# A change to a kernel

A Trainium2 kernel in raw Bass. Each change is traced through the code before it is run; then its result is given, and at the end why.

## The inputs

From the reference program:

~~~python
D_MODEL = 1024
BATCH = 1
SEQ = 512
DEPTH = 1
HEAD_DIM = 64
N_FOX_HEADS = 8
N_SB_HEADS = 8
FOX_WIDTH = N_FOX_HEADS * HEAD_DIM
SB_WIDTH = N_SB_HEADS * HEAD_DIM
N_GROUPS = 4
EXPERTS_PER_GROUP = 4
N_EXPERTS = N_GROUPS * EXPERTS_PER_GROUP
TOP_K_EXPERTS = 2
D_FF_EXPERT = D_MODEL // 2
Q_BLOCK = 128
RMS_EPS = 1e-6
N_MOD = 6
IN_SPLITS = (
    FOX_WIDTH, 2 * FOX_WIDTH, 3 * FOX_WIDTH,
    3 * FOX_WIDTH + N_FOX_HEADS,
    3 * FOX_WIDTH + N_FOX_HEADS + SB_WIDTH,
    3 * FOX_WIDTH + N_FOX_HEADS + 2 * SB_WIDTH,
    3 * FOX_WIDTH + N_FOX_HEADS + 3 * SB_WIDTH,
    3 * FOX_WIDTH + N_FOX_HEADS + 3 * SB_WIDTH + D_MODEL,
)
N_IN = 3 * FOX_WIDTH + N_FOX_HEADS + 3 * SB_WIDTH + 2 * D_MODEL
DEPTH_2 = 2
N_A_LAYERS = (DEPTH_2 + 1) // 2
N_C_LAYERS = DEPTH_2 // 2
D_FF = 4 * D_MODEL
EPS = 1e-6
NEG = -1e30
CONV_WIDTH = D_MODEL // 2
CONV_GROUPS = 8
CONV_K = 3
MLA_HEADS = 8
MLA_NOPE = 64
MLA_ROPE = 32
MLA_V = 64
MLA_KV_RANK = 256
ROPE_THETA = 10000.0
def setup_inputs(seed=0):
    out = dict(first_inputs(seed))
    for name, value in second_inputs(seed + 1).items():
        if name != "x":
            out[name + "_2"] = value
    return out
def setup_inputs(seed=0):
    import zlib
    import numpy as np
    out = dict(_drawn_inputs(seed))
    spreads = {}
    factors = {'norm1_g': 5.952,
     'b_forget': 6.237,
     'norm2_g': 3.916,
     'router_group_b': 7.004,
     'router_expert_b': 8.0,
     'a_q_norm_2': 8.0,
     'a_kv_norm_2': 5.044,
     'c_cmp_pe_k_2': 8.0}
    for name, (base, spread) in spreads.items():
        noise = np.random.default_rng([zlib.crc32(name.encode()), seed]).standard_normal(out[name].shape)
        drawn = base * np.exp(spread * noise) if base else spread * noise
        out[name] = jnp.asarray(drawn.astype(out[name].dtype))
    for name, factor in factors.items():
        out[name] = (out[name] * factor).astype(out[name].dtype)
    return out
~~~

## The kernel

This version passes the check below. Parts that the changes do not touch are left out, as marked.

~~~python
import numpy as np
import concourse.bass as bass
from concourse import mybir
F32 = mybir.dt.float32
F32R = mybir.dt.float32r
BF16 = mybir.dt.bfloat16
I32 = mybir.dt.int32
ALU = mybir.AluOpType
ACT = mybir.ActivationFunctionType
AX = mybir.AxisListType
P = 128
D = 1024
T = 512
NT = T // P
ND = D // P
# ... lines 16 to 27 left out
MLA_H, NOPE, ROPE_D = 8, 64, 32
QK_D = NOPE + ROPE_D
# ... lines 30 to 33 left out
FF = 4 * D
# ... lines 35 to 38 left out
for _name, _rows in VECS:
    VEC_AT[_name] = _n
# ... lines 41 to 43 left out
CH = {}
_n = 0
for _name, _rows in [("mod", 24), ("qkv", 12), ("gates", 12), ("wout", 4), ("moe", 96), ("ain", 10),
                     ("qup", 3), ("kvup", 1), ("aout", 4), ("up0", 16), ("down0", 16), ("cin", 10),
                     ("cout", 4), ("up1", 16), ("down1", 16)]:
    CH[_name] = _n
    _n += _rows
GR = {}
_n = 2
for _name, _rows in [("mod", 12), ("qkv", 6), ("gates", 8), ("wout", 2), ("ain", 6),
                     ("qup", 2), ("kvup", 2), ("aout", 2), ("up0", 8), ("down0", 2), ("cin", 6),
                     ("cout", 2), ("up1", 8), ("down1", 2)]:
    GR[_name] = _n
    _n += _rows
GU_AT = [0, 4, 10, 16]
DN_AT = [8, 14, 20, 22]
# ... lines 60 to 67 stand in the diff
AHEAD = 16
def constants():
    f = np.float32
    p = np.arange(P)[:, None]
    j = np.arange(T)[None, :] - (T - P)
    ident = np.eye(P, dtype=f)
    caus = np.where(j <= p, 0.0, MASKED).astype(f)
    dist = np.where(j <= p, p - j, FAR).astype(f)
    strict = np.where(np.arange(P)[None, :] < p, 0.0, MASKED).astype(f)
    tok = np.arange(T).reshape(NT, P).T.astype(f)
    starts = np.arange(NCMP) * CMP_STRIDE
    centre = (starts + (CMP_LEN - 1) / 2.0).astype(f)
# ... lines 80 to 99 left out
def program(nc, a, out, stop=99):
# ... lines 101 to 104 left out
    X = sb("X", [P, NT, D])
    ht_at = nc.sbuf_base
    HT = sb("HT", [P, ND, T])
    HTH = nc.alloc_sbuf_tensor_at("HTH", [P, ND, T], F32R, offset=ht_at)
    HTL = sb("HTL", [P, ND, T], F32R)
# ... lines 110 to 113 left out
    NAT = sb("NAT", [P, NT, D])
# ... lines 115 to 119 left out
    SW = sb("SW", [P, ND, SW_N])
    ROW = sb("ROW", [P, D])
    COLS = sb("COLS", [P, NVEC])
    MCOLS = sb("MCOLS", [P, 48])
    GS = sb("GS", [P, 2, ND])
# ... lines 125 to 139 left out
    mod_dram = nc.dram_tensor("mod_scratch", (1, 6 * D), F32).ap()
    disp = nc.dram_tensor("dispatch_rows", (ROWS + P, D), F32).ap()
    back = nc.dram_tensor("expert_rows", (ROWS, D), F32).ap()
# ... lines 143 to 156 left out
    def part_no(stage, part, turn=0, per_turn=0):
        return SPLIT[stage] + part + turn * per_turn
# ... lines 159 to 187 left out
    o_tp, o_ht = sem("O_transposed"), sem("OT_written")
# ... lines 189 to 191 left out
    x_tp, x_ht, gu_done, silu_done, act_done, a_tp, a_ht, down_done, y_ev = (
        sem(f"moe_{x}") for x in ("rows_transposed", "rows_T", "gate_up", "silu", "act",
                                  "act_transposed", "act_T", "down", "y_copied"))
# ... lines 195 to 205 left out
    ADAB, MODR = BIG[0:1, 0:6 * D], BIG[0:1, 6 * D:12 * D]
    VROWS, MROWS = BIG[0:NVEC, 12 * D:12 * D + P], BIG[0:48, 12 * D + P:12 * D + 2 * P]
    TMPB = BIG[:, 12 * D + 2 * P:12 * D + 3 * P]
# ... lines 209 to 211 left out
    OT, MT, SIG = big(0, ND, T), big(4096, ND, T), big(8192, 8, T)
    GBS = NAT[:, :, T:D]
# ... lines 214 to 222 left out
    YG = big(0, 8, D)
    ZERO = BIG[:, 15360:16384]
    FINAL_ROW = BIG[:, 8192:8192 + D]
    GBT, GCT, HVT, CQ, CKV = big(0, 4, T), big(2048, 4, T), big(4096, 4, T), big(6144, 6, T), big(9216, 2, T)
    YC, QM, KN, KM = GBT, big(2048, MLA_H, T), big(6144, NT, MLA_H, QK_D), big(12288, MLA_H, T)
    KRN, KR2, RT = big(10240, NT, 32), big(10368, NT, 32), big(10496, 3, 512)
    OT2, SQ = big(6144, 4, T), NAT
# ... lines 230 to 233 left out
    KGH, KGL = HTH, HTL
    MN = NAT
    CONV = big(12288, 4, T)
    Q2, KG, VG = big(0, ND, T), [big(4096, 4, T), big(6144, 4, T)], [big(8192, NT, 256), big(9216, NT, 256)]
# ... lines 238 to 241 left out
    H1 = big(0, FF // P, T)
# ... lines 243 to 276 left out
    with block as blk:
        @blk.sync
        def _(sp):
# ... lines 280 to 298 left out
            for g, c0 in enumerate([0, 512, 1024, 1544, 2056, 2568]):
                halves(CH["qkv"] + 2 * g, w_in, c0)
            if stop < 3:
                return
            for half in range(2):
                n = CH["gates"] + 6 * half
# ... lines 305 to 308 left out
            for half in range(2):
                halves(CH["wout"] + 2 * half, a["w_out"][0], half * W)
            if stop < 4:
                return
            with sp.Fori(0, EXPERTS // 4) as i:
                for e in range(4):
# ... lines 315 to 317 left out
                    for m in range(4):
                        w = a["expert_w_gate"] if m < 2 else a["expert_w_up"]
                        load(CH["moe"] + GU_AT[e] + m, expert(w, e, KK * (m % 2), 0), turn=i, per_turn=24)
                    for d in DOWN_AFTER[e]:
                        for half in range(2):
                            load(CH["moe"] + DN_AT[d] + half, expert(a["expert_w_down"], d, 0, half * W),
# ... lines 324 to 338 left out
            for g in range(5):
                halves(CH["ain"] + 2 * g, aw, g * W)
            qup = a["a_w_q_up_2"][0]
            load(CH["qup"], tall(qup, 0, 0))
            load(CH["qup"] + 1, tall(qup, 4, 0, 2), 2)
            load(CH["qup"] + 2, tall(qup, 0, W, 6, 256), 6, 256)
            load(CH["kvup"], tall(a["a_w_kv_up_2"][0], 0, 0, 2, 1024), 2, 1024)
            for half in range(2):
                halves(CH["aout"] + 2 * half, a["a_w_out_2"][0], half * W)
            def mlp(layer):
                w1, w2 = a["mlp_w1_2"][layer], a["mlp_w2_2"][layer]
                with sp.Fori(0, 2) as i:
                    for g in range(4):
                        for h in range(2):
                            load(CH[f"up{layer}"] + 2 * g + h,
                                 w1[h * KK * P:(h + 1) * KK * P, bass.ds(i * (4 * W) + g * W, W)]
                                 .rearrange("(t p) n -> p t n", p=P), turn=i, per_turn=8)
                with sp.Fori(0, 2) as i:
                    for m in range(8):
                        load(CH[f"down{layer}"] + m, w2[m * KK * P:(m + 1) * KK * P, bass.ds(i * W, W)]
# ... lines 359 to 363 left out
            for g in range(5):
                halves(CH["cin"] + 2 * g, cw, g * W)
            for half in range(2):
                halves(CH["cout"] + 2 * half, a["c_w_out_2"][0], half * W)
# ... lines 368 to 373 left out
        NORM_LOW = {name: ND * (n + 1) for n, name in enumerate(["qkv", "ain", "up0", "cin", "up1"])}
# ... lines 375 to 401 left out
        def move_probs(eng, copy, kind, n0, it, U, u, i, b):
# ... lines 403 to 405 left out
            rows = m[0][1]
            src = PB[4 + u % 2][0:rows, 0:len(m) * P]
            copy(PT[0:rows, u % 2, 0:len(m), :], src.rearrange("p (a b) -> p a b", b=P)).then_inc(ev[u % 2], 1)
        def splitter(split, stage, chunks, turn=0, parts_a_turn=0, chunks_a_turn=0):
            done = [0]
            def upto(n):
                while done[0] < min(n, 2 * len(chunks)):
                    q = done[0]
                    split(stage, q, chunks[q // 2], turn, parts_a_turn, chunks_a_turn)
                    done[0] += 1
            return upto
        def chunk_list(stage, count):
            return [CH[stage] + m for m in range(count)]
# ... lines 419 to 426 stand in the diff
            def link(ins):
                ins.then_inc(act_chain, 1)
                chain[0] += 1
                act.wait_ge(act_chain, chain[0])
            def first(dst, src):
                act.dma_start(dst, src).then_inc(loaded, 16)
            def rest(dst, src):
                act.dma_start(dst, src).then_inc(loaded_rest, 16)
            def later(dst, src):
                act.dma_start(dst, src).then_inc(aux_in, 16)
            def gain_row(src):
# ... lines 438 to 440 left out
            for name, rows in VECS:
# ... lines 442 to 444 left out
                first(VROWS[VEC_AT[name]:VEC_AT[name] + rows, :], src.rearrange("a (r p) -> (a r) p", p=P))
# ... lines 446 to 456 left out
            rest(BIG[:, 12 * D + 3 * P:12 * D + 4 * P], a["k_caus"][:, T - P:T])
            rest(COS[:, :, :], a["k_cos"].rearrange("p (a b) -> p a b", a=NT))
            rest(SIN[:, :, :], a["k_sin"].rearrange("p (a b) -> p a b", a=NT))
            for s in range(2):
                act.wait_ge(acc_free[s], GR["qkv"] // 2)
# ... lines 462 to 465 left out
            gain_row(row_on_all(mod_dram[0, 2 * D:3 * D]))
# ... lines 467 to 481 left out
            def affine(gain, shift, split=True):
                for d in range(0, ND, 2):
                    act.wait_ge(n_tp, tps[0] + d + 1)
                    bias = shift[:, d:d + 1] if shift is not None else 0.0
                    if split:
                        nc.scalar.activation(EXACT[d], PB[d][:, :], ACT.Identity, bias=bias, scale=gain[:, d:d + 1])
                        nc.scalar.activation(HTH[:, d, :], PB[d][:, :], ACT.Identity, bias=bias,
                                             scale=gain[:, d:d + 1]).then_inc(norm_high[0], 1)
                        continue
                    nc.scalar.activation(HT[:, d, :], PB[d][:, :], ACT.Identity, bias=bias,
                                         scale=gain[:, d:d + 1]).then_inc(n_ht, 1)
                tps[0] += ND
            def split(stage, q, n, turn, parts_a_turn, chunks_a_turn):
                act.wait_ge(arrived[n % SLOTS], slot_count(n, turn, chunks_a_turn))
# ... lines 496 to 503 stand in the diff
                for b in range(banks):
                    ins = nc.scalar.activation(dst(b), PB[b][:, 0:width], func, scale=scale)
                ins.then_inc(acc_free[0], 1)
            def pair_highs(kind, it, p):
                u0, U = ATT[kind][0], len(units(kind))
                used = AHEAD + u0 + it * U - U + 8 * (p + 1)
                wait_apart(act, qk, used)
                q, k = (QA, KA) if kind == "fox" else (QB, KB)
                for m, src in enumerate((q, k)):
                    at_ = bass.ds(it * 2 + p, 1)
                    ins = nc.scalar.copy(PAIR_H[p][:, m, :], src[:, at_, :].rearrange("p a b -> p (a b)"))
                ins.then_inc(pair_high, 1)
                if kind == "fox":
                    wait_apart(act, scored, used)
                    nc.scalar.copy(GBS[:, 2 * p:2 * p + 2, :], GB[:, bass.ds(it * 4 + 2 * p, 2), :]).then_inc(sums_in, 1)
            def attention(kind):
# ... lines 520 to 522 left out
                with act.Fori(0, turns) as it:
                    n0 = AHEAD + u0 + it * U
                    for s in range(U + lag):
# ... lines 526 to 541 left out
                        if s >= lag:
                            u, h, i, b = us[s - lag]
                            if evac_by_scalar(u, i):
                                move_probs(act, nc.scalar.copy, kind, n0, it, U, u, i, b)
            def heads_T(base, dst, count):
                for d in range(0, count, 2):
                    act.wait_ge(o_tp, base + d + 1)
                    nc.scalar.copy(dst[:, d, :], PB[d][:, :]).then_inc(o_ht, 1)
# ... lines 550 to 552 left out
            g = GR["qkv"]
            upto = splitter(split, "qkv", chunk_list("qkv", 12))
# ... lines 555 to 568 left out
            for h in range(0, NH1, 2):
                act.wait_ge(fg_mm, h + 2)
                nc.scalar.copy(GB[:, h, :], PB[h][:, :])
# ... lines 572 to 576 left out
            meet(act, "act")
            heads_T(0, OT, ND)
            if stop < 3:
                return
            meet(act, "act")
            g = GR["gates"]
            upto = splitter(split, "gates", GATE_CHUNKS)
            for half in range(2):
                for m in range(2):
                    upto(8 * half + 4 * m + 5)
                    act.wait_ge(acc_free[1], (g + 4 * half) // 2)
# ... lines 588 to 593 stand in the diff
            later(RBIAS[:, 4:20], row_on_all(a["router_expert_b"][0]))
            later(FIRSTK, a["k_first"])
            later(BASE, a["k_base"])
            later(TRI, a["k_tri"])
            later(SPK, a["k_spare"])
            gain_row(row_on_all(mod_dram[0, 5 * D:6 * D]))
            stats(X)
            affine(GS[:, 1, :], MCOLS[:, 24:32], split=False)
            act.wait_ge(r_exp_in, 1)
            nc.scalar.activation(RG[:, 1], RG[:, 0], ACT.Exp)
            nc.scalar.activation(RG[:, 9, :, 0:1], RG[:, 8, :, 0:1], ACT.Exp).then_inc(r_exp, 1)
            meet(act, "act")
# ... lines 606 to 616 left out
            def result(E, e, before):
                act.wait_ge(down_done, E + 1)
                act.wait_ge(y_out[e % 2], (before + 1) * 16)
                nc.scalar.copy(YN[e % 2][:, 0:W], PB[5][:, :])
                nc.scalar.copy(YN[e % 2][:, W:D], PB[6][:, :]).then_inc(y_ev, 1)
            expert(0, 0)
            with act.Fori(0, EXPERTS // 4) as it:
                for e in range(4):
                    E = it * 4 + e
# ... lines 626 to 630 left out
            with act.Fori(0, SPARE) as t:
                with act.If(t < n_spare):
                    E = t + EXPERTS
# ... lines 634 to 643 left out
            g = GR["ain"]
            upto = splitter(split, "ain", chunk_list("ain", 10))
# ... lines 646 to 659 left out
            evac(GR["kvup"], lambda b: KVN[:, b, 0:W])
            act.wait_ge(acc_done, GR["kvup"] + 2)
            later(CAUS, a["k_caus"])
            gain_row(row_on_all(a["norm_mix_post_2"][0]))
            for h in range(0, MLA_H, 2):
                act.wait_ge(m_tp, h + 1)
                nc.scalar.mul(QM[0:QK_D, h, :], PB[h][0:QK_D, :], QK_D ** -0.5).then_inc(m_ht, 1)
            for h in range(0, MLA_H, 2):
                act.wait_ge(m_tp, MLA_H + h + 1)
                nc.scalar.copy(KM[0:QK_D, h, :], PB[h][0:QK_D, :]).then_inc(m_ht, 1)
            meet(act, "act")
# ... lines 671 to 677 stand in the diff
                stats(X, fresh=True)
                gain_row(row_on_all(a["norm_mlp_post_2"][layer]))
                v = VEC_AT["norm_mlp_pre_2"] + 8 * layer
                affine(COLS[:, v:v + 8], None)
                g = GR[f"up{layer}"]
                with act.Fori(0, 2) as it:
                    upto = splitter(split, f"up{layer}", chunk_list(f"up{layer}", 8), it, 16, 8)
                    for m in (0, 2):
                        upto(4 * m + 6)
                        wait_apart(act, acc_done, g + m + 1 + it * 4)
                        for b in range(4):
                            dst = H1[:, bass.ds(it * 16 + 4 * m + b, 1), :].rearrange("p a b -> p (a b)")
# ... lines 690 to 692 left out
                        dst = H1[:, bass.ds(it * 16 + 4 * m, 4), :]
# ... lines 694 to 696 left out
                upto = splitter(split, f"down{layer}", chunk_list(f"down{layer}", 16))
                upto(18)
                evac(GR[f"down{layer}"], lambda b: MN[:, b, 0:W])
                upto(32)
                projection_in(GR[f"down{layer}"])
# ... lines 702 to 715 left out
            g = GR["cin"]
            upto = splitter(split, "cin", chunk_list("cin", 10))
            upto(6)
            act.wait_ge(norm_low, NORM_LOW["cin"])
# ... lines 720 to 727 left out
            for j in range(2):
                nc.scalar.copy(KG[1][0:DH, 2 * j, :], PB[j][0:DH, :])
                nc.scalar.copy(KG[1][DH:P, 2 * j + 1, :], PB[j][DH:P, :])
                ins = nc.scalar.copy(VG[1][:, 2 * j:2 * j + 2, :], PB[2 + j][:, :].rearrange("p (a b) -> p a b", a=2))
# ... lines 732 to 740 left out
            for g in range(NSA_G):
                for m in range(2):
                    nc.scalar.copy(KGH[:, 2 * g + m, :], KG[m][:, g, :]).then_inc(kg_high, 1)
# ... lines 744 to 746 left out
                    act.wait_ge(c_mm, 2 + 2 * m + par + 1)
                    nc.scalar.activation(HD[:, m, 2 * par:2 * par + 2, :].rearrange("p a b -> p (a b)"),
                                         PB[2 * m + par][0:DH, 0:2 * NCMP], ACT.Gelu_apprx_tanh,
                                         bias=BC[:, m:m + 1]).then_inc(c_act, 1)
            act.wait_ge(c_dve, 4)
            act.dma_start(KC[DH:P, :, :], KC[0:DH, :, :]).then_inc(c_dup, 16)
            act.wait_ge(c_dup, 80)
            nc.scalar.copy(KCH[:, :, :], KC[:, :, :]).then_inc(kg_high, 1)
            meet(act, "act")
            later(DIST, a["k_dist"])
            meet(act, "act")
# ... lines 758 to 764 stand in the diff
            chain = [0]
            def link(ins):
                ins.then_inc(pool_chain, 1)
                chain[0] += 1
                pool.wait_ge(pool_chain, chain[0])
            nc.gpsimd.memset(ZERO, 0.0).then_inc(zeroed, 1)
            meet(pool, "pool")
            highs = [0]
            def low_parts():
                for d in range(ND):
                    pool.wait_ge(norm_high[d % 2], highs[0] + d // 2 + 1)
                    nc.gpsimd.tensor_tensor(HTL[:, d, :], EXACT[d], HTH[:, d, :].bitcast(F32), ALU.subtract).then_inc(norm_low, 1)
                highs[0] += ND // 2
# ... lines 778 to 801 left out
            def pair_lows(kind, before, q, k):
                with pool.Fori(0, ATT[kind][1]) as it:
                    for p in range(2):
                        wait_apart(pool, pair_high, before + it * 2 + p + 1)
                        for m, src in enumerate((q, k)):
                            ins = nc.gpsimd.tensor_tensor(PAIR_L[p][:, m, :], one(src, it * 2 + p),
                                                          PAIR_H[p][:, m, :].bitcast(F32), ALU.subtract)
# ... lines 809 to 836 left out
            with pool.Fori(0, EXPERTS // 4) as it:
                for e in range(4):
                    E = it * 4 + e
# ... lines 840 to 845 left out
            with pool.Fori(0, SPARE) as t:
                with pool.If(t < n_spare):
                    E = t + EXPERTS
# ... lines 849 to 860 left out
            g = GR["ain"]
# ... lines 862 to 884 left out
            for g in range(NSA_G):
                for m in range(2):
                    pool.wait_ge(kg_high, 2 * g + m + 1)
                    n = 2 * g + m
                    nc.gpsimd.tensor_tensor(KGL[:, n, :], KG[m][:, g, :], KGH[:, n, :].bitcast(F32), ALU.subtract)
            pool.wait_ge(kg_high, 9)
            nc.gpsimd.tensor_tensor(KCL[:, :, :], KC[:, :, :], KCH[:, :, :].bitcast(F32), ALU.subtract)
# ... lines 892 to 895 left out
            with pool.Fori(0, turns) as it:
                nc.gpsimd.tensor_copy(SLS[:, :], SLOPE[:, bass.ds(it * NSA_R, NSA_R)]).then_inc(sls_ready, 1)
                wait_apart(pool, sls_ready, it + 1)
                for r in range(NSA_R):
# ... lines 900 to 905 left out
                    nc.gpsimd.tensor_tensor(QST[r][other, :], q[own, :], QST[r][own, :].bitcast(F32), ALU.subtract).then_inc(q_ready, 1)
# ... lines 907 to 917 left out
        def _(pe):
# ... lines 919 to 924 left out
            def group(g, c, kind, src, chunks=2, turn=0, groups_a_turn=0, chunks_a_turn=0, k_base=0,
                      k_total=None, opens=True, closes=True):
                if opens:
                    await_set(g, turn, groups_a_turn)
                for m in range(chunks):
                    await_chunk(c + m, turn, chunks_a_turn)
                    w = slot(c + m)
                    for b in range(4):
                        for k in range(KK):
                            kk = k_base + m * KK + k
                            if kind == "T":
                                lhs, rhs = w[:, k, b * P:(b + 1) * P], src[:, kk, :]
                            else:
                                lhs, rhs = src[:, kk, b * P:(b + 1) * P], w[:, k, :]
                            ins = pe.matmul(PB[4 * (g % 2) + b][:, :], lhs, rhs,
                                            start=(opens and m == 0 and k == 0),
                                            stop=(closes and m == chunks - 1 and k == KK - 1))
                            if b == 0 and k == 0:
                                begin(ins, c + m)
                if closes:
                    ins.then_inc(acc_done, 1)
# ... lines 946 to 952 left out
            def split_group(g, stage, q0, kind, parts=4, turn=0, groups_a_turn=0, parts_a_turn=0, wait_norm=None):
                await_set(g, turn, groups_a_turn)
                for m in range(parts):
                    q = q0 + m
                    pe.wait_ge(low_ready, part_no(stage, q, turn, parts_a_turn) + 1)
                    w = (WH[:, q % 2], WL[:, q % 2])
                    for b in range(4):
                        for k in range(2):
                            kk = 2 * (q % 2) + k if kind == "D" else 2 * m + k
                            if wait_norm is not None and (b == 0 or m == 0 and k == 0):
                                pe.wait_ge(norm_low, wait_norm - ND + max(kk, b) + 1)
                            for n, ins in enumerate(three(PB[4 * (g % 2) + b][:, :], w, k, (HTH, HTL), kk, kind,
                                                          slice(b * P, (b + 1) * P), m == 0 and k == 0,
                                                          m == parts - 1 and k == 1)):
                                if b == 0 and k == 0 and n == 0:
                                    ins.then_inc(part_begun, 1)
                                if b == 0 and k == 0 and n == 1 and q % 2 == 0:
                                    begin(ins, None)
                ins.then_inc(acc_done, 1)
# ... lines 972 to 994 left out
            rows = [0]
            def rows_to_T():
                for d in range(ND):
                    for i in range(NT):
                        if d == 0:
                            pe.wait_ge(n_xn, rows[0] * NT + i + 1)
                        ins = pe.transpose(PB[d][:, i * P:(i + 1) * P], NAT[:, i, d * P:(d + 1) * P], IDENT[:, :])
                    ins.then_inc(n_tp, 1)
                rows[0] += 1
# ... lines 1004 to 1050 left out
            for m, kind in enumerate("TTNTTN"):
                split_group(GR["qkv"] + m, "qkv", 4 * m, kind, wait_norm=NORM_LOW["qkv"] if m == 0 else None)
# ... lines 1053 to 1055 left out
            for k in range(ND):
                for n, x in enumerate((HTH, HTL)):
                    ins = pe.matmul(PB[0][0:NH1, :], SW[:, k, SW_FA:SW_FA + NH1], x[:, k, :].bitcast(F32),
                                    start=(k == 0 and n == 0), stop=(k == ND - 1 and n == 1))
# ... lines 1060 to 1075 left out
            meet(pe, "pe")
            heads_T(ND)
            pe.wait_ge(o_ht, ND)
            if stop < 3:
                return
            meet(pe, "pe")
            for half in range(2):
                c, g = CH["gates"] + 6 * half, GR["gates"] + 4 * half
                split_group(g, "gates", 8 * half, "T")
                group(g + 1, c + 2, "T", OT, chunks=1)
                split_group(g + 2, "gates", 8 * half + 4, "T")
# ... lines 1087 to 1093 stand in the diff
            for i in range(NT):
                for k in range(ND):
                    ins = pe.matmul(PB[0][:, i * 32:i * 32 + 20], HT[:, k, i * P:(i + 1) * P], SW[:, k, SW_RG:SW_N],
                                    start=(k == 0), stop=(k == ND - 1))
            ins.then_inc(r_mm, 1)
            pe.wait_ge(r_oh, 1)
            for i in range(NT):
                for m in range(i + 1):
                    pe.matmul(PB[1][:, i * EXPERTS:(i + 1) * EXPERTS], TRI if m == i else ONES[:, 0:P], OH[:, 2, m, :],
                              start=(m == 0), stop=(m == i))
            for i in range(NT):
                ins = pe.matmul(PB[2][:, 0:EXPERTS], ONES[:, 0:P], OH[:, 2, i, :], start=(i == 0), stop=(i == NT - 1))
# ... lines 1106 to 1109 left out
            def rows_T(E, e, before):
                pe.wait_ge(xs_in[e % 2], (before + 1) * 16)
                for d in range(ND):
# ... lines 1113 to 1130 left out
            def down(E, e, weights, starts):
# ... lines 1132 to 1141 left out
            with pe.Fori(0, EXPERTS // 4) as it:
                def ring(at):
                    def chunk(m):
                        await_chunk(CH["moe"] + at + m, it, 24)
                        return slot(CH["moe"] + at + m)
                    return chunk
                for e in range(4):
                    gate_up(it * 4 + e, e, ring(GU_AT[e]), True)
                    for n, d in enumerate(DOWN_AFTER[e]):
# ... lines 1151 to 1153 left out
                        down(it * 4 + d, d, ring(DN_AT[d]), True)
# ... lines 1155 to 1157 left out
            with pe.Fori(0, SPARE) as t:
                with pe.If(t < n_spare):
                    E = t + EXPERTS
# ... lines 1161 to 1164 left out
                    down(E, 0, lambda m: SPW[:, 4 + m], False)
# ... lines 1166 to 1169 left out
            for m in range(5):
                split_group(GR["ain"] + m, "ain", 4 * m, "T", wait_norm=NORM_LOW["ain"] if m == 0 else None)
            g = GR["ain"] + 5
            await_set(g)
            for i in range(NT):
                for k in range(ND):
                    for n, x in enumerate((HTH, HTL)):
                        ins = pe.matmul(PB[4][:, i * 32:(i + 1) * 32], x[:, k, i * P:(i + 1) * P].bitcast(F32),
                                        SW[:, k, SW_KR:SW_KR + 32], start=(k == 0 and n == 0), stop=(k == ND - 1 and n == 1))
# ... lines 1179 to 1189 left out
            g, c = GR["qup"], CH["qup"]
# ... lines 1191 to 1211 left out
            g, c = GR["kvup"], CH["kvup"]
# ... lines 1213 to 1229 left out
                        pe.wait_ge(m_ht, MLA_H)
                    for i in range(NT):
                        src = QN[:, i, h * QK_D:(h + 1) * QK_D] if m == 0 else KN[:, i, h, :]
                        ins = pe.transpose(PB[h][0:QK_D, i * P:(i + 1) * P], src, IDENT[:, :])
                    ins.then_inc(m_tp, 1)
            meet(pe, "pe")
            attention("mla", lambda it, h, i, b, nk: [(QS[0:QK_D, h, i * P:(i + 1) * P],
                                                       KM[0:QK_D, bass.ds(it * 2 + h, 1), 0:nk].rearrange("p a b -> p (a b)"))],
                      lambda it, h, b, j, n: KVN[:, j, bass.ds((it * 2 + h) * P + NOPE, DH)],
                      lambda it, h: pe.wait_ge(heads_in, it + NH1 + 1) if h == 0 else None)
            meet(pe, "pe")
# ... lines 1241 to 1249 stand in the diff
                with pe.Fori(0, 2) as it:
                    for m in range(4):
                        split_group(GR[f"up{layer}"] + m, f"up{layer}", 4 * m, "T", turn=it, groups_a_turn=4, parts_a_turn=16)
                meet(pe, "pe")
                for half in range(2):
                    split_group(GR[f"down{layer}"] + half, f"down{layer}", 16 * half, "D", parts=16)
            mlp(0)
            if stop < 7:
                return
            rows_to_T()
            g = GR["cin"]
            for m in range(3):
                split_group(g + m, "cin", 4 * m, "T", wait_norm=NORM_LOW["cin"] if m == 0 else None)
            for m in range(3, 5):
                await_set(g + m)
                bank = 4 * ((g + m) % 2)
                for n in range(4):
                    q = 4 * m + n
                    pe.wait_ge(low_ready, part_no("cin", q) + 1)
                    w = (WH[:, q % 2], WL[:, q % 2])
                    wv = tuple(t[:, :, 256:512] for t in w)
                    for b in range(2 + NT):
                        for k in range(2):
                            kk, ends = 2 * n + k, (n == 0 and k == 0, n == 3 and k == 1)
                            if b < 2:
                                mms = three(PB[bank + b][:, :], w, k, (HTH, HTL), kk, "T", slice(b * P, (b + 1) * P), *ends)
                            else:
                                i = b - 2
                                ends = (ends[0] and i % 2 == 0, ends[1] and i % 2 == 1)
                                mms = three(PB[bank + 2 + i // 2][:, (i % 2) * 256:(i % 2) * 256 + 256], wv, k, (HTH, HTL),
                                            kk, "N", slice(i * P, (i + 1) * P), *ends)
# ... lines 1281 to 1288 left out
            for i in range(NT):
                for k in range(ND):
                    for n, x in enumerate((HTH, HTL)):
                        ins = pe.matmul(PB[bank][:, i * 48:(i + 1) * 48], x[:, k, i * P:(i + 1) * P].bitcast(F32),
                                        SW[:, k, SW_GT:SW_GT + 48], start=(k == 0 and n == 0), stop=(k == ND - 1 and n == 1))
# ... lines 1294 to 1322 left out
                q = QST[h][:, i * P:(i + 1) * P]
                if b == 0:
                    return [(q, one_of(keys_, it, NCMP + 1)) for keys_ in (KCH, KCL)]
                return [(q, one_of(keys_, it * 2 + b - 1, nk)) for keys_ in (KGH, KGL)]
            def one_of(v, n, width):
                return v[:, bass.ds(n, 1), 0:width].rearrange("p a b -> p (a b)")
            def nsa_v(it, h, b, j, n):
                if b == 0:
                    return VCS[:, 0, :]
                return VG[b - 1][:, j, bass.ds(it * DH, DH)]
            attention("nsa", nsa_products, nsa_v, lambda it, h: pe.wait_ge(q_ready, it * NSA_R + h + 1))
            meet(pe, "pe")
# ... lines 1335 to 1341 stand in the diff
            chain = [0]
            def link(ins):
                ins.then_inc(dve_chain, 1)
                chain[0] += 1
                dve.wait_ge(dve_chain, chain[0])
            V = nc.vector
            for s in (scored, normed, ev[0], ev[1]):
                dve.sem_inc(s, AHEAD)
            for s in (acc_free[0], acc_free[1], act_done):
                dve.sem_inc(s, 1)
            V.memset(ONES[:, :], 1.0)
# ... lines 1353 to 1363 left out
            V.tensor_copy(CMB[:, :], BIG[:, 12 * D + 3 * P:12 * D + 4 * P])
# ... lines 1365 to 1369 left out
                                       in1=COLS[:, norm:norm + 8], op0=ALU.add, op1=ALU.mult)
            meet(dve, "dve")
            def stats():
                k = norm_no["dve"]
                norm_no["dve"] += 1
                dve.wait_ge(n_sq, NT * (k + 1))
                V.tensor_scalar(MS, SS, 1.0 / D, EPS, ALU.mult, ALU.add).then_inc(n_ms, 1)
                dve.wait_ge(n_rms, k + 1)
                V.reciprocal(RSTD, RMS).then_inc(n_rstd, 1)
                dve.wait_ge(n_rstd, k + 1)
            tps = [0]
# ... lines 1381 to 1389 stand in the diff
                for i in range(NT):
                    V.tensor_scalar(NAT[:, i, :], X[:, i, :], RSTD[:, i:i + 1], None, ALU.mult).then_inc(n_xn, 1)
                for d in range(1, ND, 2):
                    dve.wait_ge(n_tp, tps[0] + d + 1)
                    for dst in (EXACT[d], HTH[:, d, :]) if split else (HT[:, d, :],):
                        if shift is None:
                            ins = V.tensor_scalar(dst, PB[d][:, :], gain[:, d:d + 1], None, ALU.mult)
                        else:
                            ins = V.tensor_scalar(dst, PB[d][:, :], gain[:, d:d + 1], shift[:, d:d + 1], ALU.mult, ALU.add)
                    ins.then_inc(norm_high[1] if split else n_ht, 1)
                tps[0] += ND
# ... lines 1401 to 1467 left out
            def heads_T(base, dst, count):
                for d in range(1, count, 2):
                    dve.wait_ge(o_tp, base + d + 1)
                    V.tensor_copy(dst[:, d, :], PB[d][:, :]).then_inc(o_ht, 1)
            normed_T(GS[:, 0, :], MCOLS[:, 0:8])
            g = GR["qkv"]
            upto = splitter(split, "qkv", chunk_list("qkv", 12))
# ... lines 1475 to 1499 left out
            heads_T(0, OT, ND)
# ... lines 1501 to 1503 left out
            g = GR["gates"]
            upto = splitter(split, "gates", GATE_CHUNKS)
            for half in range(2):
                for m in range(2):
# ... lines 1508 to 1511 left out
                    for b in range(4):
                        dst = MT[:, 4 * half + b, :]
                        if m == 0:
                            ins = V.tensor_tensor(dst, PB[4 + b][:, :], SIG[:, b, :], ALU.mult)
                        else:
                            ins = V.tensor_tensor(SIG[:, 4 + b, :], PB[4 + b][:, :], SIG[:, 4 + b, :], ALU.mult)
                    ins.then_inc(acc_free[1], 1)
                    if m == 1:
                        dve.wait_ge(acc_free[1], (n + 1) // 2 + 1)
                        for b in range(4):
                            dst = MT[:, 4 * half + b, :]
                            ins = V.tensor_tensor(dst, dst, SIG[:, 4 + b, :], ALU.add)
# ... lines 1524 to 1530 stand in the diff
                for b in range(NT):
                    ins = V.tensor_tensor(SCORE[:, b, :], PB[4 * half + b][:, :], ROW[:, at_], ALU.mult)
                ins.then_inc(acc_free[half], 1)
                dve.wait_ge(acc_free[half], g // 2 + 1)
                for b in range(NT):
                    link(V.tensor_tensor(X[:, b, at_], X[:, b, at_], SCORE[:, b, :], ALU.add))
            meet(dve, "dve")
            normed_T(GS[:, 1, :], MCOLS[:, 24:32], split=False)
            dve.wait_ge(aux_in, AUX["router"])
            dve.wait_ge(r_mm, 1)
            for i in range(NT):
                link(V.tensor_tensor(RL[:, i, :], PB[0][:, i * 32:i * 32 + 20], RBIAS, ALU.add))
            def on4(v):
                return v.unsqueeze(2).broadcast_to([P, NT, 4])
            def pick(vals, diff, key, top, onehot):
                link(V.tensor_reduce(top[:, :, 0], vals, AX.X, ALU.max))
                link(V.tensor_tensor(diff, vals, on4(top[:, :, 0]), ALU.subtract))
# ... lines 1548 to 1560 left out
            V.tensor_tensor(D2[:, :, 0], TOP2[:, :, 0], TOP[:, :, 0], ALU.subtract).then_inc(r_exp_in, 1)
# ... lines 1562 to 1579 left out
            link(V.tensor_tensor(sh, cs, te, ALU.subtract))
            link(V.tensor_scalar(sh, sh, float(P), float(EXPERTS * P - P), ALU.mult, ALU.add))
            link(V.tensor_tensor(sh, sh, BASE, ALU.subtract))
# ... lines 1583 to 1623 left out
            with dve.Fori(0, SPARE) as t:
                with dve.If(t < n_spare):
                    E = t + EXPERTS
# ... lines 1627 to 1646 left out
            g = GR["ain"]
            upto = splitter(split, "ain", chunk_list("ain", 10))
# ... lines 1649 to 1665 left out
            def rope(v, heads, out_):
# ... lines 1667 to 1677 left out
                link(V.tensor_tensor(tmp[0], tmp[0], tmp[1], ALU.subtract))
# ... lines 1679 to 1685 left out
            for k in range(4):
# ... lines 1687 to 1693 left out
                link(V.tensor_tensor(YC[:, k, :], GBT[:, k, :], y, ALU.mult))
            evac(GR["qup"] + 1, lambda b: QN[:, b, W:768], width=256)
            evac(GR["kvup"] + 1, lambda b: KVN[:, b, W:D])
            dve.wait_ge(acc_free[0], GR["qup"] // 2 + 1)
            rope(QN.rearrange("p t (h d) -> p t h d", h=MLA_H), MLA_H, None).then_inc(m_qn, 1)
            for m in range(2):
                for h in range(1, MLA_H, 2):
                    dve.wait_ge(m_tp, m * MLA_H + h + 1)
                    if m == 0:
                        V.tensor_scalar(QM[0:QK_D, h, :], PB[h][0:QK_D, :], QK_D ** -0.5, None, ALU.mult).then_inc(m_ht, 1)
                    else:
                        V.tensor_copy(KM[0:QK_D, h, :], PB[h][0:QK_D, :]).then_inc(m_ht, 1)
            meet(dve, "dve")
            dve.wait_ge(aux_in, AUX["caus"])
            attention("mla", lambda it, h, i, b, nk: CAUS[:, T - P - i * P:T],
# ... lines 1709 to 1714 stand in the diff
                dve.wait_ge(row_in, ROW_NO[row])
                for i in range(NT):
                    link(V.scalar_tensor_tensor(out=MN[:, i, :], in0=MN[:, i, :], scalar=RSTD[:, i:i + 1], in1=ROW[:, :],
                                                op0=ALU.mult, op1=ALU.mult))
                    V.tensor_tensor(X[:, i, :], X[:, i, :], MN[:, i, :], ALU.add).then_inc(x_rows, 1)
            def mlp(layer):
                add_normed(f"post{layer}")
                v = VEC_AT["norm_mlp_pre_2"] + 8 * layer
                normed_T(COLS[:, v:v + 8], None)
                g = GR[f"up{layer}"]
                with dve.Fori(0, 2) as it:
                    upto = splitter(split, f"up{layer}", chunk_list(f"up{layer}", 8), it, 16, 8)
                    for m in (1, 3):
                        upto(4 * m + 6)
                        dve.wait_ge(acc_done, g + m + 1 + it * 4)
                        for b in range(4):
                            dst = H1[:, bass.ds(it * 16 + 4 * m + b, 1), :].rearrange("p a b -> p (a b)")
# ... lines 1732 to 1734 left out
                        dst = H1[:, bass.ds(it * 16 + 4 * m, 4), :]
                        V.tensor_tensor(dst, dst, dst, ALU.mult)
                meet(dve, "dve")
                upto = splitter(split, f"down{layer}", chunk_list(f"down{layer}", 16))
                upto(32)
                evac(GR[f"down{layer}"] + 1, lambda b: MN[:, b, W:D])
# ... lines 1741 to 1745 left out
            g = GR["cin"]
            upto = splitter(split, "cin", chunk_list("cin", 10))
# ... lines 1748 to 1767 left out
            dve.wait_ge(c_mm, 7)
            V.tensor_copy(KC[0:DH, :, 0:NCMP].rearrange("p (b a) n -> p a b n", a=2),
                          PB[7][0:DH, 0:4 * NCMP].rearrange("p (a b n) -> p a b n", a=2, b=2)).then_inc(c_dve, 1)
            dve.wait_ge(c_mm, 8)
            V.tensor_copy(VC[:, :, :].rearrange("p (b a) n -> p a b n", a=2),
                          PB[6][0:NCMP, 0:4 * DH].rearrange("p (a b n) -> p a b n", a=2, b=2)).then_inc(c_dve, 1)
            meet(dve, "dve")
            dve.wait_ge(aux_in, AUX["dist"])
            meet(dve, "dve")
            def nsa_bias_of(it, h, i, b, nk):
                return CBIAS[:, h, i * NCMP:(i + 1) * NCMP] if b == 0 else BIAS[:, h, T - P - i * P:T]
# ... lines 1779 to 1784 stand in the diff
            dve.sem_inc(stored, 1)
        @blk.sync
        def _(sp):
            if stop < 99:
                return
            sp.wait_ge(stored, 1)
            sp.dma_start(out[0].rearrange("(i p) d -> p i d", p=P), X[:, :, :]).then_inc(stored, 16)
            sp.wait_ge(stored, 17)
_INS = ["x", "c", "ada_w", "ada_b", "norm1_g", "w_in", "b_forget", "w_branch_fox", "w_branch_sb", "w_out", "norm2_g",
        "router_group_w", "router_group_b", "router_expert_w", "router_expert_b", "expert_w_gate", "expert_w_up",
        "expert_w_down", "final_g", "norm_mix_pre_2", "norm_mix_post_2", "norm_mlp_pre_2", "norm_mlp_post_2",
        "mlp_w1_2", "mlp_w2_2", "a_w_in_2", "a_conv_w_2", "a_q_norm_2", "a_w_q_up_2", "a_kv_norm_2", "a_w_kv_up_2",
        "a_w_out_2", "c_w_in_2", "c_cmp_pe_k_2", "c_cmp_w1_k_2", "c_cmp_w2_k_2", "c_cmp_pe_v_2", "c_cmp_w1_v_2",
        "c_cmp_w2_v_2", "c_w_out_2"]
def kernel(**inputs):
# ... lines 1800 to 1808 left out
    out = nc.dram_tensor("out", (1, T, D), F32, kind="ExternalOutput").ap()
# ... lines 1810 to 1812 left out
~~~

## The check

Each version is built for the chip and then run in the instruction-level simulator with its race detector on. The run must end, and the outputs must be finite and agree with the reference within bounds. A version can fail by a data race, a semaphore race, a deadlock, NaN or inf, wrong values, a read of memory that it has not written, or a refusal by the build. The simulator fills memory that was never written with NaN and refuses most reads of bytes that still belong to an earlier tile.

## Change 1, to the kernel above

~~~diff
--- before.py
+++ after.py
@@ -60,8 +60,8 @@
 DOWN_AFTER = [[], [0], [1], [2, 3]]
 SPLIT = {}
 _n = 0
-for _name, _chunks in [("qkv", 12), ("gates", 8), ("ain", 10), ("up0", 16), ("down0", 16), ("cin", 10), ("up1", 16),
-                       ("down1", 16)]:
+for _name, _chunks in [("qkv", 12), ("gates", 8), ("wout", 4), ("ain", 10), ("aout", 4), ("up0", 16), ("down0", 16),
+                       ("cin", 10), ("cout", 4), ("up1", 16), ("down1", 16)]:
     SPLIT[_name] = _n
     _n += 2 * _chunks
 FOX0, SB0, MLA0, NSA0 = 0, 32, 64, 96
@@ -419,8 +419,13 @@
         GATE_CHUNKS = [CH["gates"] + m for m in (0, 1, 3, 4, 6, 7, 9, 10)]
         def halves_of(n, q):
             return slot(n)[:, 2 * (q % 2):2 * (q % 2) + 2, :]
-        def h1_part(q):
-            return H1[:, 2 * (q % 16):2 * (q % 16) + 2, :]
+        def tiles_of(v, q):
+            return v[:, 2 * q:2 * q + 2, :]
+        INPUTS = {
+            "wout": lambda q: tiles_of(MT, q % 4), "cout": lambda q: tiles_of(OT, q % 4),
+            "aout": lambda q: tiles_of(YC if q % 4 < 2 else OT2, q % 2),
+            "down0": lambda q: tiles_of(H1, q % 16), "down1": lambda q: tiles_of(H1, q % 16),
+        }
         @blk.scalar
         def _(act):
             chain = [0]
@@ -496,8 +501,8 @@
                 if SPLIT[stage] + q > 1:
                     act.wait_ge(part_begun, part_no(stage, q, turn, parts_a_turn))
                 ins = nc.scalar.copy(WH[:, q % 2], halves_of(n, q))
-                if stage.startswith("down"):
-                    ins = nc.scalar.copy(HTH[:, 2 * (q % 2):2 * (q % 2) + 2, :], h1_part(q))
+                if stage in INPUTS:
+                    ins = nc.scalar.copy(HTH[:, 2 * (q % 2):2 * (q % 2) + 2, :], INPUTS[stage](q))
                 ins.then_inc(high_ready, 1)
             def evac(g, dst, func=ACT.Copy, scale=1.0, banks=4, width=T):
                 act.wait_ge(acc_done, g + 1)
@@ -588,6 +593,8 @@
                     if half:
                         act.wait_ge(half_merged, half)
                     evac(g + 4 * half + 2 * m, lambda b: SIG[:, 4 * m + b, :], ACT.Sigmoid)
+            upto = splitter(split, "wout", chunk_list("wout", 4))
+            upto(8)
             meet(act, "act")
             meet(act, "act")
             later(RBIAS[:, 0:4], row_on_all(a["router_group_b"][0]))
@@ -671,7 +678,11 @@
             attention("mla")
             meet(act, "act")
             heads_T(8, OT2, 4)
+            act.wait_ge(o_ht, ND + 4)
+            upto = splitter(split, "aout", chunk_list("aout", 4))
+            upto(6)
             evac(GR["aout"], lambda b: MN[:, b, 0:W])
+            upto(8)
             def mlp(layer):
                 projection_in(GR["aout" if layer == 0 else "cout"])
                 stats(MN, KVN)
@@ -758,7 +769,11 @@
             attention("nsa")
             meet(act, "act")
             heads_T(12, OT, ND)
+            act.wait_ge(o_ht, 2 * ND + 4)
+            upto = splitter(split, "cout", chunk_list("cout", 4))
+            upto(6)
             evac(GR["cout"], lambda b: MN[:, b, 0:W])
+            upto(8)
             mlp(1)
         @blk.gpsimd
         def _(pool):
@@ -1087,7 +1102,7 @@
                 group(g + 3, c + 5, "T", OT, chunks=1, k_base=4)
             meet(pe, "pe")
             for half in range(2):
-                group(GR["wout"] + half, CH["wout"] + 2 * half, "N", MT)
+                split_group(GR["wout"] + half, "wout", 4 * half, "D")
             meet(pe, "pe")
             rows_to_T()
             pe.wait_ge(n_ht, ND)
@@ -1241,9 +1256,7 @@
             heads_T(4)
             pe.wait_ge(o_ht, ND + 4)
             for half in range(2):
-                g, c = GR["aout"] + half, CH["aout"] + 2 * half
-                group(g, c, "N", YC, chunks=1, closes=False)
-                group(g, c + 1, "N", OT2, chunks=1, opens=False)
+                split_group(GR["aout"] + half, "aout", 4 * half, "D")
             def mlp(layer):
                 rows_to_T()
                 pe.wait_ge(norm_low, NORM_LOW[f"up{layer}"])
@@ -1335,7 +1348,7 @@
             heads_T(ND)
             pe.wait_ge(o_ht, 2 * ND + 4)
             for half in range(2):
-                group(GR["cout"] + half, CH["cout"] + 2 * half, "N", OT)
+                split_group(GR["cout"] + half, "cout", 4 * half, "D")
             mlp(1)
         @blk.vector
         def _(dve):
@@ -1381,9 +1394,9 @@
             def split(stage, q, n, turn, parts_a_turn, chunks_a_turn):
                 dve.wait_ge(high_ready, part_no(stage, q, turn, parts_a_turn) + 1)
                 ins = V.tensor_tensor(WL[:, q % 2], halves_of(n, q), WH[:, q % 2].bitcast(F32), ALU.subtract)
-                if stage.startswith("down"):
+                if stage in INPUTS:
                     rows = slice(2 * (q % 2), 2 * (q % 2) + 2)
-                    ins = V.tensor_tensor(HTL[:, rows, :], h1_part(q), HTH[:, rows, :].bitcast(F32), ALU.subtract)
+                    ins = V.tensor_tensor(HTL[:, rows, :], INPUTS[stage](q), HTH[:, rows, :].bitcast(F32), ALU.subtract)
                 ins.then_inc(low_ready, 1)
             def normed_T(gain, shift, split=True):
                 stats()
@@ -1524,7 +1537,9 @@
                         ins.then_inc(half_merged, 1)
             meet(dve, "dve")
             dve.wait_ge(row_in, ROW_NO["gate1"])
+            upto = splitter(split, "wout", chunk_list("wout", 4))
             for half in range(2):
+                upto(6 + 2 * half)
                 g = GR["wout"] + half
                 dve.wait_ge(acc_done, g + 1)
                 at_ = slice(half * W, (half + 1) * W)
@@ -1709,6 +1724,8 @@
                       lambda it, h, i: NAT[:, i, bass.ds((it * 2 + h) * DH, DH)])
             meet(dve, "dve")
             heads_T(8, OT2, 4)
+            upto = splitter(split, "aout", chunk_list("aout", 4))
+            upto(8)
             evac(GR["aout"] + 1, lambda b: MN[:, b, W:D])
             def add_normed(row):
                 stats()
@@ -1779,6 +1796,8 @@
             attention("nsa", nsa_bias_of, lambda it, h, i: NAT[:, i, bass.ds((it * NSA_R + h) * DH, DH)])
             meet(dve, "dve")
             heads_T(12, OT, ND)
+            upto = splitter(split, "cout", chunk_list("cout", 4))
+            upto(8)
             evac(GR["cout"] + 1, lambda b: MN[:, b, W:D])
             mlp(1)
             dve.drain()
~~~

### Trace

1. The diff in order.
- SPLIT: gains "wout", "aout" and "cout" (4 chunks, 8 parts each), which shifts later offsets.
- INPUTS: names the left operands MT, OT, YC/OT2 and H1.
- act split: copies INPUTS tiles to HTH for every stage in INPUTS; signals high_ready.
- act after gates: `upto(8)` for wout, placed before two `meet(act, "act")` lines.
- act aout and cout: a wait on o_ht, `upto(6)`, evac, `upto(8)`.
- PE: three groups become `split_group(..., "D")` on WH, WL, HTH, HTL and banks 0-7.
- DVE split: HTL from INPUTS; low_ready. New uptos for wout (6, 8), aout (8) and cout (8).

2. Offsets. SPLIT["qkv"] = 0, "gates" = 24, "wout" = 24 + 16 = 40, "ain" = 48. PE begins qkv parts in six `split_group` calls of 4, giving 24, and gates parts in four calls of 4, giving 16. Each part increments once: `ins.then_inc(part_begun, 1)` under b == 0, k == 0, n == 0. So part_begun is 40 when PE has finished issuing the gates stage. The numbering of the new stage matches what PE has begun.

3. Operand indices. A wout part q uses chunk q // 2 and WH[:, q % 2]. In "D", `kk = 2 * (q % 2) + k` gives 0,1 for even and 2,3 for odd parts. The copies write HTH[:, 0:2] and HTH[:, 2:4]. For half 0, q = 0..3 take MT tiles 0-1, 2-3, 4-5, 6-7; for half 1, q = 4..7 repeat them. For aout, q % 4 = 0, 1 give YC 0-1, 2-3 and q % 4 = 2, 3 give OT2 0-1, 2-3. For cout, OT 0..7. Every contraction covers its 8 tiles or 4 + 4 tiles, in bounds.

4. Does the first wout copy on act overwrite HTH while gates still read it? The last act evac of the gates loop has half = 1, m = 1, so its group is GR["gates"] + 6, and evac opens with `act.wait_ge(acc_done, g + 1)`. On PE that is `split_group(g + 2, "gates", 8 * half + 4, "T")` for half 1, the last gates reader of HTH and HTL. The remaining `group(g + 3, ..., OT, ...)` reads OT. The Trainium skill's TensorE page states that matmuls complete in program order, so the earlier reads are done too. This write is ordered.

5. Is MT[:, 0:2] written before part 0 reads it? DVE writes MT tiles 0-3 in half 0, and act passes `act.wait_ge(half_merged, half)` with half = 1 before its half-1 evacs. Part 0's MT read therefore follows the merge. Its WH[0] write waits part_begun >= 40: gates part 15 has begun, so part 14, which used WH[0], has completed. Part 0 goes through and high_ready reaches 41.

6. Part 1 on act. The wait is:
`if SPLIT[stage] + q > 1: act.wait_ge(part_begun, part_no(stage, q, turn, parts_a_turn))`, that is part_begun >= 41. By step 2 the value is 40, and the 41st increment comes from the first matmul of wout part 0. On PE the order is:
`meet(pe, "pe")`
`for half in range(2): split_group(GR["wout"] + half, "wout", 4 * half, "D")`
`meet(pe, "pe")`.
So the increment lies behind PE's meet.

7. Which act meet pairs with that PE meet? Counting from the shared point: act has meet, `heads_T(0, OT, ND)`, meet, gates, then `upto(8)`, meet, meet. PE has meet, `heads_T(ND)`, the o_ht wait, meet, gates, meet, wout, meet. The meet behind PE's gates is therefore the one that act reaches only after `upto(8)`. DVE has gates, `meet(dve, "dve")`, its wout work, then another meet, in the same alignment.

8. Could meet let PE through without act? Its definition is left out. The printed use is a meeting of the three engines: each calls it with its own name, in matching counts. Act in particular calls it twice in a row with no work of its own between, which serves only as keeping its place across the wout stage. Read as such a barrier, PE waits for act's arrival and act waits for PE's 41st begun part.

9. Could DVE break the cycle? Part 0 on PE also needs `pe.wait_ge(low_ready, part_no(...) + 1)`, 41, written by DVE's wout splitter. That splitter is called in `upto(6 + 2 * half)` after `meet(dve, "dve")` and `dve.wait_ge(row_in, ROW_NO["gate1"])`. So DVE too stands behind the meet. Even if PE alone were let through, it would need DVE through as well. Nothing else in the printed lines increments part_begun.

10. Had parts 2 and 3 been reachable, they would read MT tiles 4-7, which DVE merges in half 1 after group GR["gates"] + 7. Act has no printed wait for that merge ahead of `upto(8)`. Part 1 reads tiles 2-3, already merged, and part 2 needs part_begun >= 42, behind PE's and DVE's meets. Under the barrier the cycle stops act before this can become a race.

11. aout. Act runs heads_T, then `act.wait_ge(o_ht, ND + 4)`, so odd OT2 tiles from DVE have landed; YC was written before the earlier meets. No meet stands between act's uptos and PE's groups: `upto(6)` needs at most part 4 begun, which PE issues in the second half once bank set and low_ready allow. DVE's `upto(8)` only waits on high_ready; its seventh part needs act's part 6, which act issues after the GR["aout"] evac, and that needs parts 0-3 only. No cycle there.

12. cout repeats this with `act.wait_ge(o_ht, 2 * ND + 4)`, OT tiles 0-7 and HTH, whose KGH contents were last used in attention before the meet. The o_ht wait covers both engines' tile writes. This place closes too, so the fault is confined to wout.

13. Weighing. The aout and cout stages run their splitters on the same side of the last meet as the matmuls. For wout, act must finish eight parts before its meet while part 1 already needs a matmul that PE and DVE hold behind that meet. Semaphore part_begun stays at 40 against a wait for 41, on every schedule. The residual doubt is the unseen body of meet. The forecast is a hang: act in `upto(8)`, PE and DVE in their meets.

Verdict before the run: it deadlocks (chance of passing: 4 in 100).

### Result

The version deadlocked.

~~~text
DeadlockException: Deadlock detected!
simulate(): machine quiescent with 7 timeline(s) still parked — deadlock:
  The program has branches, so an instruction said to be still to come may never run.
  Core 0: PE is stuck at I-5785 (EventSemaphore, just before kernel.py:967): met (Sem110) is 27 and must be >= 28. PL I-3211 (Drain, just before kernel.py:839) would add 1, but PL is stuck at it; 40 more instructions would add to it.
  Core 0: ACT is stuck at I-1405 (TensorCopy, kernel.py:503): part_begun (Sem117) is 40 and must be >= 41. PE I-5786 (Matmult, kernel.py:967) would add 1, but comes 1 instruction after I-5785, where PE is stuck; 159 more instructions would add to it.
  Core 0: DVE is stuck at I-13109 (EventSemaphore, just before kernel.py:1396): met (Sem110) is 27 and must be >= 28. PL I-3211 (Drain, just before kernel.py:839) would add 1, but PL is stuck at it; 40 more instructions would add to it.
  Core 0: SP is stuck at I-195 (DMACopy, kernel.py:283): chunk_begun (Sem106) is 48 and must be >= 49. PE I-5787 (Matmult, kernel.py:967) would add 1, but comes 2 instructions after I-5785, where PE is stuck; 107 more instructions would add to it.
  Core 0: PL is stuck at I-3211 (Drain, just before kernel.py:839): met (Sem110) is 27 and must be >= 28. ACT I-1431 (Drain, just before kernel.py:441) would add 1, but comes 20 instructions after I-1405, where ACT is stuck; 40 more instructions would add to it.
~~~

## Trying a fix

Steps 6 and 7 found this: ACT waits for part_begun 41 at 40, while PE stands at met 27 of 28 before that matmul; DVE and PL await ACT too. The repair must split wout behind the meet that ends gates. The printed aout and cout splitters already are.

~~~diff
--- before.py
+++ after.py
@@ -594,7 +594,7 @@
                         act.wait_ge(half_merged, half)
                     evac(g + 4 * half + 2 * m, lambda b: SIG[:, 4 * m + b, :], ACT.Sigmoid)
+            meet(act, "act")
             upto = splitter(split, "wout", chunk_list("wout", 4))
             upto(8)
-            meet(act, "act")
             meet(act, "act")
             later(RBIAS[:, 0:4], row_on_all(a["router_group_b"][0]))
~~~

ACT now arrives before its first wout part, so PE and DVE pass, and the number of meets is unchanged. The same meet orders every MT merge before the copies. Parts 0 to 7 then alternate through high_ready, low_ready and part_begun without a cycle. The risk is an alias in the left-out lines, such as SCORE over HTH, HTL, WH or WL, or a hidden fault in aout or cout; both seem less likely than a pass. Chance of passing: 83 in 100.

The patched version passed the check.

The run confirms that the wout parts complete once ACT meets first, and that no alias or fault in the left-out lines, aout or cout fails the check; it was not run on a chip. The patch cures the fault and undoes no line of the change's purpose. It gives up one overlap: ACT's part 0 copies can no longer precede the meet. The try's "must split wout behind the meet" is stricter than needed: only part 1 and later parts wait for a count made behind the meet, so `upto(1)` could have stayed ahead of it (not run).

## Why change 1 failed

The deciding rule comes from the code and the message: an engine must not wait, ahead of a meet, for an increment that another engine makes behind that meet. Before the change the wout stage was a plain `group` on MT, and act had no work between its two meets, so no wait crossed them. On a chip the same waits would be unsatisfiable; the Trainium skill's page on hangs lists that as a usual cause of one (not run).

The trace in hindsight. The forecast of the trace was right, and steps 6 and 7 decided it. Step 8 is false in "a meeting of the three engines": Pool takes part too, as the printed `meet(pool, "pool")` shows and as the message confirms with PL parked at met. Step 8 also took the barrier's nature from the calls, since the body of `meet` is left out; the message settles that doubt. The conditional race of step 10 on MT tiles 4-7 is not in the patched version, because its act meets first, behind DVE's merge. Steps 11 and 12 found no cycle in aout and cout, and the patched version passed with those lines unchanged.

To carry over. When a splitter stage that waits on its consumer's progress is added beside an all-engine meet, check that the producer waits ahead of that meet for no count that the consumer adds only behind it. Count the semaphore part by part: parts whose waits are met without the consumer's later work may stay ahead of the meet, if what they read and overwrite is ordered without the meet too (step 10).
